# RMS statistics of the attention output: squares moved into the last head's attention steps, reciprocal roots batched over tiles

A Trainium2 kernel in Tile, reviewed for correctness before it was run.

## The reference

~~~python
import jax, jax.numpy as jnp
from jax import lax
import numpy as np
D_MODEL = 1024
BATCH = 1
SEQ = 2048
DEPTH = 1
DEC_BATCH = 8
DEC_SEQ = 16
PAST_LEN = 256
CHUNK = 64
Q_BLOCK = 128
MIX_WIDTH = D_MODEL
CONV_DIM = MIX_WIDTH // 2
ATTN_DIM = MIX_WIDTH - CONV_DIM
QK_DIM = 64
N_HEADS = ATTN_DIM // (2 * QK_DIM)
V_DIM = 2 * QK_DIM
CONV_W = 3
D_FF = 4 * D_MODEL
LN_EPS = 1e-5
ALPHA = (2 * DEPTH) ** 0.25
BETA = (8 * DEPTH) ** -0.25
QK_COLS = N_HEADS * 2 * QK_DIM
V_COLS = N_HEADS * V_DIM
IN_WIDTH = 3 * CONV_DIM + 2 * QK_COLS + V_COLS
kernel_name = "hybrid_conv_diffattn_stream_step"
def layer_norm(x, g, b):
    xf = x.astype(jnp.float32)
    mu = xf.mean(-1, keepdims=True)
    var = jnp.square(xf - mu).mean(-1, keepdims=True)
    return ((xf - mu) * lax.rsqrt(var + LN_EPS) * g.astype(jnp.float32) + b.astype(jnp.float32)).astype(x.dtype)
def rms_norm(x, g):
    xf = x.astype(jnp.float32)
    ms = jnp.square(xf).mean(-1, keepdims=True)
    return (xf * lax.rsqrt(ms + LN_EPS) * g.astype(jnp.float32)).astype(x.dtype)
def project(x, w_in):
    B, S, _ = x.shape
    z = jnp.einsum('bsd,de->bse', x, w_in)
    o1, o2, o3 = CONV_DIM, 2 * CONV_DIM, 3 * CONV_DIM
    o4, o5 = o3 + QK_COLS, o3 + 2 * QK_COLS
    gate_b = z[..., :o1]
    u = z[..., o1:o2] * z[..., o2:o3]
    q = z[..., o3:o4].reshape(B, S, N_HEADS, 2, QK_DIM)
    k = z[..., o4:o5].reshape(B, S, N_HEADS, 2, QK_DIM)
    v = z[..., o5:].reshape(B, S, N_HEADS, V_DIM)
    return gate_b, u, q, k, v
def causal_conv(u_ext, w):
    L = u_ext.shape[1] - (CONV_W - 1)
    return sum(w[j] * u_ext[:, j:j + L] for j in range(CONV_W))
def diff_attn_block(q, q_pos, k, v, k_pos, lam):
    s = jnp.einsum('bqhcd,bkhcd->bhcqk', q * (QK_DIM ** -0.5), k).astype(jnp.float32)
    mask = (k_pos[None, :] // CHUNK) <= (q_pos[:, None] // CHUNK)
    s = jnp.where(mask, s, -jnp.inf)
    p = jax.nn.softmax(s, axis=-1)
    a = p[:, :, 0] - lam * p[:, :, 1]
    return jnp.einsum('bhqk,bkhd->bqhd', a.astype(v.dtype), v)
def prompt_attention(q, k, v, lam):
    B, S = q.shape[:2]
    nb = S // Q_BLOCK
    pos = jnp.arange(S, dtype=jnp.int32)
    qb = q.reshape(B, nb, Q_BLOCK, N_HEADS, 2, QK_DIM).transpose(1, 0, 2, 3, 4, 5)
    pb = pos.reshape(nb, Q_BLOCK)
    out = lax.map(lambda a: diff_attn_block(a[0], a[1], k, v, pos, lam), (qb, pb))
    return out.transpose(1, 0, 2, 3, 4).reshape(B, S, N_HEADS, V_DIM)
def finish_layer(x, gate_b, conv_out, attn_o, lambda_init, subln_g, w_out,
                 ln1_g, ln1_b, w_ff1, w_ff2, ln2_g, ln2_b):
    B, S, _ = x.shape
    y_conv = gate_b * conv_out
    attn_o = rms_norm(attn_o, subln_g) * (1.0 - lambda_init)
    mixed = jnp.concatenate([y_conv, attn_o.reshape(B, S, ATTN_DIM)], axis=-1)
    x1 = layer_norm(ALPHA * x + jnp.einsum('bse,ed->bsd', mixed, w_out), ln1_g, ln1_b)
    hdn = jnp.square(jax.nn.relu(jnp.einsum('bsd,df->bsf', x1, w_ff1)))
    return layer_norm(ALPHA * x1 + jnp.einsum('bsf,fd->bsd', hdn, w_ff2), ln2_g, ln2_b)
def setup_inputs(seed: int = 0) -> dict:
    key = jax.random.key(seed)
    ks = jax.random.split(key, 20)
    nrm = lambda k, shp: jax.random.normal(k, shp, jnp.float32)
    col_scale = jnp.concatenate([jnp.ones((IN_WIDTH - V_COLS,), jnp.float32),
                                 jnp.full((V_COLS,), BETA, jnp.float32)])
    return {
        "x_prompt": nrm(ks[0], (BATCH, SEQ, D_MODEL)),
        "x_sample": nrm(ks[1], (DEC_BATCH, DEC_SEQ, D_MODEL)),
        "cache_k": nrm(ks[2], (DEPTH, DEC_BATCH, PAST_LEN, N_HEADS, 2 * QK_DIM)),
        "cache_v": BETA * nrm(ks[3], (DEPTH, DEC_BATCH, PAST_LEN, N_HEADS, V_DIM)),
        "state_conv": nrm(ks[4], (DEPTH, DEC_BATCH, CONV_W - 1, CONV_DIM)),
        "w_in": nrm(ks[5], (DEPTH, D_MODEL, IN_WIDTH)) * (D_MODEL ** -0.5) * col_scale,
        "conv_w": nrm(ks[6], (DEPTH, CONV_W, CONV_DIM)) * (CONV_W ** -0.5),
        "lambda_q1": 0.1 * nrm(ks[7], (DEPTH, QK_DIM)),
        "lambda_k1": 0.1 * nrm(ks[8], (DEPTH, QK_DIM)),
        "lambda_q2": 0.1 * nrm(ks[9], (DEPTH, QK_DIM)),
        "lambda_k2": 0.1 * nrm(ks[10], (DEPTH, QK_DIM)),
        "subln_g": 1.0 + 0.01 * nrm(ks[11], (DEPTH, V_DIM)),
        "w_out": nrm(ks[12], (DEPTH, MIX_WIDTH, D_MODEL)) * (MIX_WIDTH ** -0.5) * BETA,
        "ln1_g": 1.0 + 0.01 * nrm(ks[13], (DEPTH, D_MODEL)),
        "ln1_b": 0.01 * nrm(ks[14], (DEPTH, D_MODEL)),
        "w_ff1": nrm(ks[15], (DEPTH, D_MODEL, D_FF)) * (D_MODEL ** -0.5) * BETA,
        "w_ff2": nrm(ks[16], (DEPTH, D_FF, D_MODEL)) * (D_FF ** -0.5) * BETA,
        "ln2_g": 1.0 + 0.01 * nrm(ks[17], (DEPTH, D_MODEL)),
        "ln2_b": 0.01 * nrm(ks[18], (DEPTH, D_MODEL)),
    }
def reference(x_prompt, x_sample, cache_k, cache_v, state_conv, w_in, conv_w,
              lambda_q1, lambda_k1, lambda_q2, lambda_k2, subln_g, w_out,
              ln1_g, ln1_b, w_ff1, w_ff2, ln2_g, ln2_b):
    xp, xs = x_prompt, x_sample
    Bp, Sp = xp.shape[:2]
    Bs, Ss = xs.shape[:2]
    kp_l, vp_l, cp_l, ks_l, vs_l, cs_l = [], [], [], [], [], []
    for l in range(DEPTH):
        lambda_init = 0.8 - 0.6 * float(np.exp(-0.3 * l))
        lam = (jnp.exp(jnp.sum(lambda_q1[l].astype(jnp.float32) * lambda_k1[l].astype(jnp.float32)))
               - jnp.exp(jnp.sum(lambda_q2[l].astype(jnp.float32) * lambda_k2[l].astype(jnp.float32)))
               + lambda_init)
        lp = (lambda_init, subln_g[l], w_out[l], ln1_g[l], ln1_b[l], w_ff1[l], w_ff2[l], ln2_g[l], ln2_b[l])
        gb, u, q, k, v = project(xp, w_in[l])
        u_ext = jnp.concatenate([jnp.zeros((Bp, CONV_W - 1, CONV_DIM), u.dtype), u], axis=1)
        conv_out = causal_conv(u_ext, conv_w[l])
        attn_o = prompt_attention(q, k, v, lam)
        kp_l.append(k.reshape(Bp, Sp, N_HEADS, 2 * QK_DIM))
        vp_l.append(v)
        cp_l.append(u_ext[:, -(CONV_W - 1):])
        xp = finish_layer(xp, gb, conv_out, attn_o, *lp)
        gb, u, q, k, v = project(xs, w_in[l])
        u_ext = jnp.concatenate([state_conv[l].astype(u.dtype), u], axis=1)
        conv_out = causal_conv(u_ext, conv_w[l])
        k_all = jnp.concatenate(
            [cache_k[l].reshape(Bs, PAST_LEN, N_HEADS, 2, QK_DIM).astype(k.dtype), k], axis=1)
        v_all = jnp.concatenate([cache_v[l].astype(v.dtype), v], axis=1)
        q_pos = PAST_LEN + jnp.arange(Ss, dtype=jnp.int32)
        k_pos = jnp.arange(PAST_LEN + Ss, dtype=jnp.int32)
        attn_o = diff_attn_block(q, q_pos, k_all, v_all, k_pos, lam)
        ks_l.append(k.reshape(Bs, Ss, N_HEADS, 2 * QK_DIM))
        vs_l.append(v)
        cs_l.append(u_ext[:, -(CONV_W - 1):])
        xs = finish_layer(xs, gb, conv_out, attn_o, *lp)
    k_prompt = jnp.stack(kp_l, 0)
    v_prompt = jnp.stack(vp_l, 0)
    conv_prompt = jnp.stack(cp_l, 0)
    k_sample = jnp.stack(ks_l, 0)
    v_sample = jnp.stack(vs_l, 0)
    conv_sample = jnp.stack(cs_l, 0)
    return (xp, xs, k_prompt, v_prompt, conv_prompt, k_sample, v_sample, conv_sample)
_first_inputs = setup_inputs
def setup_inputs(seed=0):
    import zlib
    import numpy as np
    out = dict(_first_inputs(seed))
    spreads = {}
    factors = {'lambda_q1': 3.821,
     'lambda_k1': 5.937,
     'lambda_q2': 8.0,
     'lambda_k2': 8.0,
     'subln_g': 8.0,
     'ln1_g': 5.451,
     'ln1_b': 5.719,
     'ln2_g': 5.736,
     'ln2_b': 5.802}
    for name, (base, spread) in spreads.items():
        noise = np.random.default_rng([zlib.crc32(name.encode()), seed]).standard_normal(out[name].shape)
        drawn = base * np.exp(spread * noise) if base else spread * noise
        out[name] = __import__('jax').numpy.asarray(drawn.astype(out[name].dtype))
    for name, factor in factors.items():
        out[name] = (out[name] * factor).astype(out[name].dtype)
    return out
_narrow_inputs = setup_inputs
def setup_inputs(seed=0):
    out = dict(_narrow_inputs(seed))
    wider = {'lambda_q1': 12.0,
     'lambda_k1': 12.0,
     'lambda_k2': 4.3,
     'subln_g': 5.92,
     'ln1_g': 5.66,
     'ln1_b': 5.6,
     'ln2_g': 6.41,
     'ln2_b': 6.45}
    for name, times in wider.items():
        mean = out[name].mean()
        out[name] = (mean + times * (out[name] - mean)).astype(out[name].dtype)
    return out
_drawn_inputs = setup_inputs
def setup_inputs(seed=0):
    import zlib
    import numpy as np
    out = dict(_drawn_inputs(seed))
    spreads = {}
    factors = {}
    for name, (base, spread) in spreads.items():
        noise = np.random.default_rng([zlib.crc32(name.encode()), seed]).standard_normal(out[name].shape)
        drawn = base * np.exp(spread * noise) if base else spread * noise
        out[name] = __import__('jax').numpy.asarray(drawn.astype(out[name].dtype))
    for name, factor in factors.items():
        out[name] = (out[name] * factor).astype(out[name].dtype)
    return out
~~~

## The kernel before

This version passed the check below.

Parts that the change does not touch are left out, as marked.

~~~python
import math
from contextlib import ExitStack
import numpy as np
import concourse.bass as bass
import concourse.tile as tile
from concourse import mybir
from concourse._compat import with_exitstack
F32 = mybir.dt.float32
F32R = mybir.dt.float32r
AF = mybir.ActivationFunctionType
ALU = mybir.AluOpType
AX = mybir.AxisListType
PSUM = bass.MemoryType.PSUM
DRAM = bass.MemoryType.DRAM
P = 128
D = 1024
KT = D // P
SEQ = 2048
DB, DS = 8, 16
PAST = 256
TOK = SEQ + DB * DS
NT = TOK // P
H = 4
FF = 4096
NF = FF // P
EPS = 1e-5
ALPHA = 2.0 ** 0.25
LAMBDA_INIT = 0.8 - 0.6 * math.exp(-0.0)
NEG = -3.0e38
TILES = [NT - 1 - i for i in range(NT)]
ORDER = [TILES[i] for i in (5, 0, 6, 1, 7, 2, 8, 3, 9, 4)] + TILES[10:]
AHEAD = 2
NORMS = (2, 4, 6, 8, 10, 12)
TURNS = (5, 9, 13)
FULL = (0, 1, 2, 3)
QSCALE = 0.125
# ... lines 37 to 46 left out
def hybrid_layer(ctx: ExitStack, tc: tile.TileContext, A):
    nc = tc.nc
    def split(hi, lo, src, lo_eng, hi_eng=None):
        if hi_eng is None:
            nc.scalar.copy(hi, src)
# ... lines 52 to 58 left out
    def pool(name, bufs, **kw):
        return tc.tile_pool(name=name, bufs=bufs, reuse_waits="tile", **kw)
    const = ctx.enter_context(pool("const", 1))
    dram = ctx.enter_context(tc.tile_pool(name="scratch", bufs=1, space=DRAM))
    ident = const.tile([P, P], F32, name="ident")
    nc.gpsimd.dma_start(ident, A["ident"])
    cols = const.tile([P, 3], F32, name="cols")
# ... lines 66 to 69 left out
    ln1c = const.tile([P, 2, KT], F32, name="ln1c")
    nc.gpsimd.dma_start(ln1c, A["ln1c"])
    rsum = const.tile([P, NT, 2], F32, name="rsum")
    early, decs = ExitStack(), ExitStack()
    const = early.enter_context(pool("const2", 1))
    onesd = const.tile([P, P], F32, name="onesd")
    nc.gpsimd.memset(onesd, 1.0 - LAMBDA_INIT)
    dec_ = decs.enter_context(pool("dec", 1, side="right"))
    dmask = dec_.tile([P, P], F32, name="dmask")
    nc.gpsimd.dma_start(dmask, A["dmask"])
    cw = dec_.tile([P, 4, 3], F32, name="cw")
    nc.gpsimd.dma_start(cw, A["conv_w"])
    scst = dec_.tile([P, 4, DB, 2], F32, name="scst")
    nc.gpsimd.dma_start(scst, A["state"])
    nlam = dec_.tile([P, 1], F32, name="nlam")
    qdec = dec_.tile([P, H, 2, P], F32, name="qdec")
    nc.gpsimd.memset(qdec, 0.0)
    hist = dec_.tile([P, 4, 2], F32, name="hist")
    nc.gpsimd.memset(hist, 0.0)
    kdec = dec_.tile([P, H, P], F32, name="kdec")
    vdec = dec_.tile([P, H, P], F32, name="vdec")
    q_sc = [dram.tile([2, 2, 64, SEQ], F32, name=f"q_sc{h}") for h in range(H)]
    k_sc = [dram.tile([P, 2, SEQ], F32, name=f"k_sc{h}") for h in range(H)]
    v_sc = [dram.tile([P, 1 + (h not in FULL), SEQ // P, P], F32, name=f"v_sc{h}") for h in range(H)]
    mixd = dram.tile([NT, P, D], F32, name="mixd")
    yc = dram.tile([4, P, TOK], F32, name="yc")
    attn = dram.tile([H, P, TOK], F32, name="attn")
    x1d = dram.tile([NT, P, D], F32, name="x1d")
    FORMS = ("22", "11", "S3", "S1", "S2", "12", "S4")
    hf = [dram.tile([P, len(FORMS), 8 * P], F32, name=f"hf{p}") for p in range(FF // P // 2)]
    hodd = [dram.tile([P, P], F32, name=f"hodd{f}") for f in range(NF)]
    x1f = [{nm: dram.tile([P, 4, 384], F32, name=f"x1f{nm}{g}") for nm in ("11", "21", "T2", "T3", "T4", "T1", "22")}
           for g in range(2)]
    NAMES = ("11", "T1", "21", "T2", "T3", "T4", "22")
    PRODUCTS = tuple(zip(("11", "S1", "12", "S2", "S3", "22", "S4"), NAMES))
    def w_sources(pool, ra, rb, other=None):
        other = other or nc.gpsimd
        a11, a12, a21, a22 = ra[:, :4], ra[:, 4:], rb[:, :4], rb[:, 4:]
        S = {nm: pool.tile([P, 4, P], F32, name="w" + nm) for nm in ("S1", "S2", "S3", "S4")}
# ... lines 109 to 114 left out
    def products(N, psum, tmp, X, W, S, form, out, after=None, lead=0):
        nxt, banks = {}, {}
        def product(xn):
# ... lines 118 to 120 left out
            if not more:
                banks[key] = psum.tile([P, 512], F32, name="pf")[:, :N]
# ... lines 123 to 158 left out
    PLAIN = (("11", "S1", "12", "22"), ("S2", "S3", "S4", "22"))
    def plain(N, psum, X, W, S, place, form, out, after):
        nxt = {}
        bank = {}
        for step, xn in enumerate(("11", "21", "12", "22")):
            k, half = xn[0] == "2", int(xn[1]) - 1
            for j in range(2):
                wn = place[2 * k + j]
                if not k:
                    bank[j, half] = psum.tile([P, 512], F32, name="pf")[:, :N]
# ... lines 169 to 180 left out
    with ExitStack() as ph:
# ... lines 182 to 190 left out
        GROUPS = ((0, 320), (640, 384), (1408, 384))
        PAIRS = ((16, 17), (18, 19), (12, 13), (14, 15), (20, 21), (22, 23),
                 (4, 8), (5, 9), (0, 1), (6, 10), (7, 11), (2, 3))
        def x_quads(g):
            o, N = GROUPS[g]
            return {nm: xr.tile([P, 4, 384], F32, name="r" + nm)[:, :, :N] for nm in ("11", "21", "12", "22", "T1")}
# ... lines 197 to 206 left out
        def x_form(X, R, nm, N, pieces=4, lo_eng=None):
            hl = [xf.tile([P, 4, 384], F32R, name=f"x{'T1' if nm == '12' else nm}{p}")[:, :, :N] for p in "hl"]
# ... lines 209 to 213 left out
        def raw_w():
            return [rwp.tile([P, KT, P], F32, name="raw") for _ in range(2)]
# ... lines 216 to 220 left out
        def w_form(S, nm, pieces=4):
            hl = [wf.tile([P, 4, P], F32R, name=f"w{nm}{p}") for p in "hl"]
# ... lines 223 to 226 left out
        def lam_scalar():
            lamv = ek.tile([P, 4, 64], F32, name="lamv", tag="e2", bufs=3)
            nc.gpsimd.dma_start(lamv, A["lam"].partition_broadcast(P))
            lprod = ek.tile([P, 2, 64], F32, name="lprod", tag="e2", bufs=3)
            nc.vector.tensor_mul(lprod, lamv[:, 0::2, :], lamv[:, 1::2, :])
            lsum = ek.tile([P, 4], F32, name="lsum")
# ... lines 233 to 236 left out
        def hl_tile():
            return ek.tile([P, 2, 384], F32R, name="e2", bufs=3)
# ... lines 239 to 260 left out
        def out_v(h, o, n, npr, c):
            nc.scalar.dma_start(A["v_out"][h, :, o:o + n], c)
            ps = ps_v.tile([P, 512], F32, name="pv")
# ... lines 264 to 273 left out
            for a, w, m in runs:
# ... lines 275 to 282 left out
                if h in FULL:
                    v = ek.tile([P, 2, 384], F32, name="v", tag="e2", bufs=3)[:, 0]
# ... lines 285 to 290 left out
        def conv(ct, o, n2, C):
            N = n2 // 2
            npr = min(n2, SEQ - o)
            u = tp.tile([P, 2 + 768], F32, name="u")
# ... lines 295 to 299 left out
            y = tp.tile([P, 768], F32, name="y", bufs=2)
# ... lines 301 to 304 left out
            if npr < n2:
                v3 = lambda t, a: t[:, a:a + DB * DS].rearrange("p (b t) -> p b t", b=DB)
                nc.gpsimd.dma_start(A["conv_p"][ct], u[:, npr:npr + 2])
                ud = tp.tile([P, DB, DS + 2], F32, name="ud")
# ... lines 309 to 317 left out
        def project(g, pair, X, W, S, ys, after, place=None):
            o, N = GROUPS[g]
            C = {}
# ... lines 321 to 345 left out
            def tmp(nm):
                return tp.tile([P, 384], F32, name=nm, bufs=4 if nm == "c" else 1)[:, :N]
# ... lines 348 to 370 left out
        X, W = {}, {}
        S = sources(raws, PLAIN[0])
        N = GROUPS[0][1]
# ... lines 374 to 383 left out
        for k, (g, i) in enumerate(steps):
# ... lines 385 to 387 left out
            S = {}
            if k + 1 < len(steps):
                S = sources(nxt, place_of(steps[k + 1][1]))
            if k + 2 < len(steps):
                nxt = load_w(PAIRS[steps[k + 2][1]])
            if g < 2 and i == 2:
                R = x_quads(g + 1)
# ... lines 395 to 411 left out
            W = project(g, PAIRS[i], X, W, S, ys, after, place_of(i))
# ... lines 413 to 415 left out
            X = Y or X
    ffn, xst = ExitStack(), ExitStack()
    groups = (TILES[0:5:2] + TILES[1:5:2], TILES[5:11], TILES[11:])
    def x_forms(pool, n):
        return {nm: [pool.tile([P, 4, n * 64], F32R, name=f"x{nm}{p}") for p in "hl"]
                for nm in NAMES}
    def turn(bank, X, i, tiles):
        n = len(tiles) * 64
        c = slice(i * P, i * P + n)
        def transposed(a):
# ... lines 426 to 431 left out
            return pair
        def put(nm, src, eng):
            split(X[nm][0][:, :, c], X[nm][1][:, :, c], src, eng)
        ps = [transposed(a) for a in tiles]
# ... lines 436 to 448 left out
    NPAIR = NF // 2
    RING = 8
    loads = []
    def load_w1(p):
        raws = [rwp.tile([P, KT, P], F32, name="raw") for _ in range(2)]
# ... lines 454 to 458 left out
    def w1_form(S, nm):
        hl = [w1p.tile([P, 4, P], F32R, name=f"w{nm}{p}", tag="w" + p) for p in "hl"]
        split(*hl, S[nm], nc.vector)
        return hl
    with ExitStack() as ph:
# ... lines 464 to 474 left out
        def finish_av(av, n, h, t0):
            af = stp.tile([P, 256], F32, name="af")
            nc.scalar.copy(af[:, :n], av[:, :n])
            nc.sync.dma_start(attn[h, :, t0:t0 + n], af[:, :n])
        def decode_steps(h):
            X = {}
            def cached(b2):
                if b2 == 0:
                    X["st"] = ps_t.tile([P, 512], F32, name="pt").rearrange("p (k c b t) -> p k c b t", k=2, c=2, b=DB)
                kc = pp.tile([P, 2, PAST], F32, name="kc", tag="p")
# ... lines 485 to 490 left out
            def softmax():
                st = pp.tile([P, 512], F32, name="st", tag="p")
                nc.scalar.copy(st, X["st"].rearrange("p k c b t -> p (k c b t)"))
                nm = stp.tile([P, 2], F32, name="dnm")
                sm = stp.tile([P, 2], F32, name="dsm")
                ab = []
                for c in range(2):
                    r = slice(64 * c, 64 * c + 64)
                    s = ps_s.tile([P, 512], F32, name="s")
# ... lines 500 to 505 left out
                    pt = pp.tile([P, 512], F32, name="dp", tag="p")
# ... lines 507 to 509 left out
                cf = stp.tile([P, 2], F32, name="dcf")
# ... lines 511 to 515 left out
                at_ps = ps_t.tile([P, 512], F32, name="pt")
                for kb in range(3):
                    nc.tensor.transpose(at_ps[:, kb * P:(kb + 1) * P], ab[0][:, kb * P:(kb + 1) * P], ident)
                aT = pp.tile([P, 4, P], F32, name="daT", tag="p")
                nc.scalar.copy(aT[:, :3, :].rearrange("p k t -> p (k t)"), at_ps[:, :384])
                X["aT"] = aT
                X["av"] = ps_t.tile([P, 512], F32, name="pt")
                nc.tensor.matmul(X["av"][:, :P], vdec[:, h, :], aT[:, 2, :], start=True, stop=False)
            def values(b2):
                vc = pp.tile([P, 2, 2, P], F32, name="vc", tag="p")
# ... lines 526 to 537 left out
        def load_k(h, c):
            kt = kvp.tile([P, 2, 512], F32R, name="kt", tag="kv")
            nc.sync.dma_start(kt.bitcast(F32), k_sc[h][:, :, c * 512:c * 512 + 512])
            return kt
        def load_v(h, c):
            if h in FULL:
                vt = kvp.tile([P, 4, P], F32, name="vt", tag="kv")
                nc.sync.dma_start(vt, v_sc[h][:, 0, 4 * c:4 * c + 4, :])
                return vt
            vt = kvp.tile([P, 2, 4, P], F32R, name="vt", tag="kv")
# ... lines 548 to 555 left out
        def pair_steps(h, jp, kv):
            t0 = jp * 256
            nch = len(key_chunks((2 * jp + 2) * P))
            prob, X = {}, {}
            def start():
                aq, ql = (qp.tile([P, 2, 256], F32R, name=nm) for nm in ("aq", "ql"))
# ... lines 562 to 566 left out
                X["nm"] = stp.tile([P, 2, nch, 2], F32, name="nm", tag="nm")
                X["sm"] = stp.tile([P, 2, nch, 2], F32, name="sm", tag="sm")
            def scores(qb, ci, ko, kn, nk):
                aq, ql = X["q"]
                nm, sm = X["nm"], X["sm"]
                qsl = slice(qb * P, qb * P + P)
                ss = [ps_s.tile([P, 512], F32, name="s") for c in range(2)]
                pos = 0
                for kc_, kr, m in key_pieces(ko, kn):
                    kt = kv[kc_][0][:, :, kr:kr + m]
                    for c in range(2):
                        nc.tensor.matmul(ss[c][:, pos:pos + m], aq[:, c, qsl], kt[:, c], start=True, stop=False)
                        nc.tensor.matmul(ss[c][:, pos:pos + m], ql[:, c, qsl], kt[:, c], start=False, stop=True)
                    pos += m
                for c, s in enumerate(ss):
                    if ko + kn == nk:
                        nc.vector.memset(s[0:64, kn - 64:kn], NEG)
                    nc.vector.tensor_reduce(nm[:, qb, ci, c:c + 1], s[:, :kn], axis=AX.X, op=ALU.max, negate=True)
                    pt = pp.tile([P, 512], F32, name="p")
                    nc.scalar.activation(pt[:, :kn], s[:, :kn], AF.Exp, bias=nm[:, qb, ci, c:c + 1],
                                         accum_out=sm[:, qb, ci, c:c + 1])
                    prob[qb, ci, c] = pt
            def stats():
                nm, sm = X["nm"], X["sm"]
                cf = stp.tile([P, 2, nch, 2], F32, name="cf", tag="cf")
                X["cf"] = cf
                if nch > 1:
                    nM = stp.tile([P, 2, 2], F32, name="nM")
                    nc.vector.tensor_reduce(nM, nm.rearrange("p q k c -> p q c k"), axis=AX.X, op=ALU.min)
                    dl = stp.tile([P, 2, nch, 2], F32, name="dl", tag="dl")
# ... lines 597 to 599 left out
                    ls = stp.tile([P, 2, 2], F32, name="ls")
                    nc.vector.tensor_reduce(ls, sm.rearrange("p q k c -> p q c k"), axis=AX.X, op=ALU.add)
                    rl = stp.tile([P, 2, 2], F32, name="rl")
                    nc.vector.reciprocal(rl, ls)
                    nc.vector.tensor_scalar(rl[:, :, 1], rl[:, :, 1], nlam, None, op0=ALU.mult)
                    nc.vector.tensor_mul(cf, cf, rl.unsqueeze(2).to_broadcast([P, 2, nch, 2]))
                else:
                    nc.vector.reciprocal(cf, sm)
                    nc.vector.tensor_scalar(cf[:, :, 0, 1], cf[:, :, 0, 1], nlam, None, op0=ALU.mult)
            def scale(qb, ci, kn):
                p1 = prob[qb, ci, 1]
                nc.gpsimd.tensor_scalar(p1[:, :kn], p1[:, :kn], X["cf"][:, qb, ci, 1:2], 1.0,
                                        op0=ALU.mult, op1=ALU.mult)
            def combine(qb, ci, kn):
                p0, p1 = prob[qb, ci, 0], prob[qb, ci, 1]
                count[0] += 1
                if count[0] * 6 // 16 > (count[0] - 1) * 6 // 16:
                    nc.gpsimd.tensor_scalar(p0[:, :kn], p0[:, :kn], X["cf"][:, qb, ci, 0:1], 1.0,
                                            op0=ALU.mult, op1=ALU.mult)
                    nc.gpsimd.tensor_add(p0[:, :kn], p0[:, :kn], p1[:, :kn])
                else:
                    nc.vector.scalar_tensor_tensor(p0[:, :kn], p0[:, :kn], X["cf"][:, qb, ci, 0:1], p1[:, :kn],
                                                   op0=ALU.mult, op1=ALU.add)
            def a_block(qb, kb):
                for ci, (ko, kn) in enumerate(key_chunks((2 * jp + 1 + qb) * P)):
                    if ko <= kb * P < ko + kn:
                        return prob[qb, ci, 0][:, kb * P - ko:kb * P - ko + P]
            def transposes(g):
                last = g == jp
                pt = ps_t.tile([P, 512], F32, name="pt")
                blocks = [(0, 0), (0, 1), (1, 1)] if last else [(0, 0), (0, 1), (1, 0), (1, 1)]
                for i, (k2, qb) in enumerate(blocks):
                    nc.tensor.transpose(pt[:, i * P:(i + 1) * P], a_block(qb, 2 * g + k2), ident)
                w = len(blocks) * P
                if h in FULL:
                    a = X["a", g] = atp.tile([P, 512], F32, name="a", tag="ah")
                    nc.scalar.copy(a[:, :w], pt[:, :w])
                    return
                ah = atp.tile([P, 512], F32R, name="ah")
                al = atp.tile([P, 512], F32R, name="al")
                split(ah[:, :w], al[:, :w], pt[:, :w], nc.vector)
                X["a", g] = ah, al
            def values(g):
                if g == 0:
                    X["av"] = ps_a.tile([P, 512], F32, name="pa")
                av, last = X["av"], g == jp
                a = X["a", g]
                for k2 in range(2):
                    kb = 2 * g + k2
                    vt = kv[kb // 4][1]
                    if last and k2 == 1:
                        o, i = av[:, P:256], slice(256, 384)
                    else:
                        o, i = av[:, :256], slice(256 * k2, 256 * k2 + 256)
                    first, end = kb == 0, last and k2 == 1
                    if h in FULL:
                        nc.tensor.matmul(o, vt[:, kb % 4, :], a[:, i], start=first, stop=end)
                    else:
                        mm3(o, vt[:, 0, kb % 4, :], vt[:, 1, kb % 4, :], a[0][:, i], a[1][:, i], first, end)
            front = [(0.0, start)]
            for qb in range(2):
                nk = (2 * jp + 1 + qb) * P
                for ci, (ko, kn) in enumerate(key_chunks(nk)):
                    front.append((kn / 300.0, lambda a=(qb, ci, ko, kn, nk): scores(*a)))
            front.append((0.0, stats))
            back, done = [], set()
            for ci in range(nch):
                for qb in range(2):
                    kn = key_chunks((2 * jp + 1 + qb) * P)[ci][1]
                    back.append((0.0, lambda a=(qb, ci, kn): scale(*a)))
            back.append((0.3, lambda: None))
            def combines(g):
                for kb in (2 * g, 2 * g + 1):
                    for qb in range(2):
                        for ci, (ko, kn) in enumerate(key_chunks((2 * jp + 1 + qb) * P)):
                            if ko <= kb * P < ko + kn and (qb, ci) not in done:
                                done.add((qb, ci))
                                back.append((0.0, lambda a=(qb, ci, kn): combine(*a)))
            combines(0)
            for g in range(jp + 1 + 1):
                if g + 1 <= jp:
                    combines(g + 1)
                if g <= jp:
                    back.append((0.45, lambda g=g: transposes(g)))
                if g >= 1:
                    back.append((0.65, lambda g=g: values(g - 1)))
            back.append((0.1, lambda: finish_av(X["av"], 256, h, t0)))
            return front, back
        count = [0]
        def merge(*streams):
            streams = [s for s in streams if s]
            tot = [sum(c for c, _ in s) + 1e-6 for s in streams]
            pos, acc = [0] * len(streams), [0.0] * len(streams)
            while True:
                best = None
                for i, s in enumerate(streams):
                    if pos[i] < len(s):
                        f = (acc[i] + s[pos[i]][0] / 2) / tot[i]
                        if best is None or f < best[0]:
                            best = f, i
                if best is None:
                    return
                i = best[1]
# ... lines 703 to 707 left out
        def load_wo(j):
            raw, wh, wl = (kvp.tile([P, D], dt, name=f"wo{nm}", tag="kv")
# ... lines 710 to 712 left out
            for half in range(2):
                hs = slice(half * 512, half * 512 + 512)
                wo[j, half] = wh[:, hs], wl[:, hs]
        wc = []
        def load_wc(j):
            raw = mp_.tile([P, D], F32, name="wcraw", tag="z", bufs=3)
            nc.sync.dma_start(raw, A["w_out"][j])
            wc.append([wcp.tile([P, D], F32R, name=f"wc{nm}") for nm in "hl"])
            split(*wc[j], raw, nc.gpsimd)
        def conv_half(t):
            X = {}
            def load():
                if t == ORDER[0]:
                    for j in range(4):
                        load_wc(j)
                yt = mp_.tile([P, 4, P], F32, name="at", bufs=4)
                nc.sync.dma_start(yt, yc[:, :, t * P:(t + 1) * P].rearrange("c p t -> p c t"))
                X["z"] = mp_.tile([P, D], F32, name="z", bufs=3)
                nc.sync.dma_start(X["z"], A["x"][t])
                X["m"] = [mp_.tile([P, 4, P], F32R, name=f"m{nm}") for nm in "hl"]
                split(*X["m"], yt, nc.gpsimd)
            def part(half, j):
                if j == 0:
                    X["ps"] = ps_t.tile([P, 512], F32, name="pt")
                ps, (mh, ml) = X["ps"], X["m"]
                hs = slice(half * 512, half * 512 + 512)
                mm3(ps, mh[:, j, :], ml[:, j, :], wc[j][0][:, hs], wc[j][1][:, hs], j == 0, j == 3)
                if j == 3:
                    z = X["z"][:, hs]
                    nc.vector.scalar_tensor_tensor(z, z, ALPHA, ps, op0=ALU.mult, op1=ALU.add)
                    nc.sync.dma_start(mixd[t, :, hs], z)
            return [(0.0, load)] + [(0.64, lambda a=(half, j): part(*a)) for half in range(2) for j in range(4)]
        fill = [step for t in ORDER for step in conv_half(t)]
        nfill, spent = len(fill), 0.0
        order = [(h, jp) for h in range(H) for jp in range(7, -1, -1)]
        pend = []
        total = 1.03 * sum(jp + 2 for _, jp in order)
        for h, jp in order:
            if jp == 7:
                kv = {}
                dec = decode_steps(h)
                front, back = pair_steps(h, jp, kv)
                front.pop(0)[1]()
                for c in range(4):
                    kv[c] = [load_k(h, c)]
                for c in range(4):
                    kv[c].append(load_v(h, c))
            else:
                front, back = pair_steps(h, jp, kv)
            nd = 3 if jp in (6, 5, 4) else 0
            md, dec = dec[:nd], dec[nd:]
            spent += jp + 2
            take = min(len(fill), round(spent / total * nfill) - (nfill - len(fill)))
            mine, fill = fill[:take], fill[take:]
            merge(front, pend, mine, md)
            pend = back
            if h == H - 1 and jp in (5, 3, 2, 1):
                load_wo({5: 0, 3: 1, 2: 2, 1: 3}[jp])
        def rstd_of(pool, out, var, shape, nm, k=1.0):
            sd = pool.tile(shape, F32, name=nm + "sd")
            nc.scalar.activation(sd, var, AF.Sqrt, bias=epst, scale=k)
            nc.vector.reciprocal(out, sd)
            ve = pool.tile(shape, F32, name=nm + "ve")
            nc.vector.tensor_scalar(ve, var, -0.5 * k, -0.5 * EPS, op0=ALU.mult, op1=ALU.add)
            y2 = pool.tile(shape, F32, name=nm + "y2")
            if shape[1] == 1:
                nc.vector.scalar_tensor_tensor(y2, ve, out, out, op0=ALU.mult, op1=ALU.mult)
            else:
                nc.vector.tensor_mul(y2, out, out)
                nc.vector.tensor_mul(y2, y2, ve)
            nc.vector.scalar_tensor_tensor(out, y2, 1.5, out, op0=ALU.add, op1=ALU.mult)
        def layer_norm(pool, r, g, b, nm, norm=None, mul=None, add=None):
            st = pool.tile([P, 2, 6], F32, name=nm + "st")
            for j in range(2):
                nc.vector.bn_stats(st[:, j, :], r[:, j * 512:(j + 1) * 512])
            mv = pool.tile([P, 2], F32, name=nm + "mv")
            nc.vector.bn_aggr(mv, st)
            rs = pool.tile([P, 1], F32, name=nm + "rs")
            rstd_of(pool, rs, mv[:, 1:2], [P, 1], nm)
            if norm is None:
                nc.vector.scalar_tensor_tensor(r, r, mv[:, 0:1], g, op0=ALU.subtract, op1=ALU.mult)
                nc.vector.scalar_tensor_tensor(r, r, rs, b, op0=ALU.mult, op1=ALU.add)
                return
            if norm is nc.scalar:
                shift = pool.tile([P, 1], F32, name=nm + "sh")
                nc.vector.scalar_tensor_tensor(shift, mv[:, 0:1], -1.0, rs, op0=ALU.mult, op1=ALU.mult)
                nc.scalar.activation(r, r, AF.Identity, bias=shift, scale=rs)
            else:
                norm.tensor_scalar(r, r, mv[:, 0:1], rs, op0=ALU.subtract, op1=ALU.mult)
            mul.tensor_mul(r, r, g)
            add.tensor_add(r, r, b)
        def mix_rms(t):
            s = slice(t * P, (t + 1) * P)
            at = mp_.tile([P, 4, P], F32, name="at", bufs=4)
            nc.sync.dma_start(at, attn[:, :, s].rearrange("h p t -> p h t"))
            sq = mp_.tile([P, 4, P], F32, name="sq", tag="at", bufs=4)
            nc.scalar.activation(sq, at, AF.Square)
            mp = ps_t.tile([P, 512], F32, name="pt")
            for h in range(H):
                nc.tensor.matmul(mp[:, h:h + 1], sq[:, h, :], meand, start=True, stop=True)
            ms = mp_.tile([P, H], F32, name="ms")
            nc.vector.tensor_copy(ms, mp[:, :H])
            rms = mp_.tile([P, H], F32, name="rms")
            rstd_of(mp_, rms, ms, [P, H], "rm")
            return t, at, rms
        def mix_prep(t, at, rms):
            if ORDER.index(t) % 3 == 2:
                z = kvp.tile([P, D], F32, name="z", tag="kv")
            else:
                z = mp_.tile([P, D], F32, name="z", bufs=3)
            nc.sync.dma_start(z, mixd[t])
            bc = ps_t.tile([P, 512], F32, name="pt")
            for h in range(H):
                dg = mp_.tile([P, P], F32, name="dg", bufs=4)
                nc.vector.tensor_scalar(dg, ident, rms[:, h:h + 1], None, op0=ALU.mult)
                nc.tensor.matmul(bc[:, h * P:(h + 1) * P], onesd, dg, start=True, stop=True)
            atf = at.rearrange("p h t -> p (h t)")
            nc.vector.scalar_tensor_tensor(atf, atf, gcol, bc, op0=ALU.mult, op1=ALU.mult)
            m = [mp_.tile([P, 4, P], F32R, name=f"m{nm}") for nm in "hl"]
            split(*m, at, nc.vector)
            return z, m
        q_rms, q_prep = [], []
        merge(pend, fill, [(0.2, lambda t=t: q_rms.append(mix_rms(t))) for t in ORDER[:AHEAD + 1]]
              + [(0.9, lambda: q_prep.append(mix_prep(*q_rms.pop(0))))] * AHEAD)
        pa.close()
        decs.close()
        wsp = ffn.enter_context(pool("wsp", 1, side="right"))
# ... lines 840 to 843 left out
        gb = op.tile([P, 2, D], F32, name="gb1", bufs=1)
        nc.gpsimd.dma_start(gb[:, 0, :], A["ln1_g"].partition_broadcast(P))
        nc.gpsimd.dma_start(gb[:, 1, :], A["ln1_b"].partition_broadcast(P))
        def mix_out(t, z, m):
            for half in range(2):
                ps = ps_s.tile([P, 512], F32, name="s")
                hs = slice(half * 512, half * 512 + 512)
                for j in range(4):
                    mm3(ps, m[0][:, j, :], m[1][:, j, :], wo[j, half][0], wo[j, half][1], j == 0, j == 3)
                if t in groups[0]:
                    nc.vector.tensor_add(z[:, hs], ps, z[:, hs])
                else:
                    nc.vector.scalar_tensor_tensor(z[:, hs], ps, 1.0, z[:, hs], op0=ALU.mult, op1=ALU.add,
                                                   accum_out=rsum[:, t, half:half + 1])
            if t in groups[0]:
                layer_norm(op, z, gb[:, 0, :], gb[:, 1, :], "l1", nc.scalar, nc.vector, nc.gpsimd)
            nc.scalar.dma_start(x1d[t], z)
        X = x_forms(xtp, len(groups[0]))
        done, turned = [], 0
        banks = (p.tile([P, 512], F32, name=nm) for p, nm in ((ps_a, "pa"), (ps_t, "pt"), (ps_t, "pt"), (ps_t, "pt")) * 3)
        for i, t in enumerate(ORDER):
            if i + AHEAD + 1 < NT:
                q_rms.append(mix_rms(ORDER[i + AHEAD + 1]))
            if q_rms:
                q_prep.append(mix_prep(*q_rms.pop(0)))
            z, m = q_prep.pop(0)
            mix_out(t, z, m)
            if len(done) == 2 or turned == 2 and done:
                turn(lambda: next(banks), X, turned, done)
                done, turned = [], turned + 1
            if t in groups[0]:
                done.append(z)
            if i == 8:
                S, W = sums_w1(load_w1(0)), {}
# ... lines 878 to 880 left out
    with ffn as ph:
# ... lines 882 to 888 left out
        def ff1(n, p, X, W, S, at):
            N, w = 64 * n, n // 2 * P
            F = {nm: hp.tile([P, k, 384], F32, name="h" + nm) for nm, k in (("22", 1), ("11", 4), ("12", 2))}
            R = {"22": F["22"][:, 0], "11": F["11"][:, 0], "S3": F["11"][:, 1], "S1": F["11"][:, 2],
                 "S2": F["11"][:, 3], "12": F["12"][:, 0], "S4": F["12"][:, 1]}
            def put(nm):
                k = F[nm].shape[1]
                nc.sync.dma_start(hf[p][:, FORMS.index(nm):FORMS.index(nm) + k, at:at + w], F[nm][:, :, :w])
            def out(j, half, c, psum=False):
                nm = {(0, 0): "22", (1, 1): "11", (1, 0): "21", (0, 1): "12"}[j, half]
                r = tmp("21") if nm == "21" else R[nm][:, :N]
                nc.scalar.activation(r, c, AF.Relu)
                nc.scalar.activation(r, r, AF.Square)
                if w < N:
                    nc.sync.dma_start(hodd[p + NPAIR * j][:, 64 * half:64 * half + 64], r[:, w:N])
                if nm == "21":
                    nc.vector.tensor_sub(R["S3"][:, :w], R["11"][:, :w], r[:, :w])
                    nc.gpsimd.tensor_add(R["S1"][:, :w], r[:, :w], R["22"][:, :w])
                    nc.gpsimd.tensor_sub(R["S2"][:, :w], R["S1"][:, :w], R["11"][:, :w])
                    put("11")
                elif nm == "22":
                    put("22")
                elif nm == "12":
                    nc.vector.tensor_sub(R["S4"][:, :w], r[:, :w], R["S2"][:, :w])
                    put("12")
            def tmp(nm):
                return tp.tile([P, 384], F32, name=nm, bufs=2 if nm in ("c", "21") else 1)[:, :N]
            return products(N, ps_f, tmp, X, W, S, w1_form, out, lead=RING - len(PRODUCTS))
        def odd_prep(f):
            raw = w2p.tile([P, D], F32, name="wr", tag=f"wr{f % 2}")
            with tc.issue_after(loads[-1]):
                nc.sync.dma_start(raw, A["w_ff2"][f])
            w = [w2p.tile([P, D], F32R, name="w2" + q) for q in "hl"]
            split(*w, raw, nc.vector)
            hr = w2p.tile([P, P], F32, name="hr")
            nc.sync.dma_start(hr, hodd[f])
            h = [w2p.tile([P, P], F32R, name="h" + q) for q in "hl"]
            split(*h, hr, nc.vector)
            return h, w
        def odd_step(f, banks, h, w):
            for half in range(2):
                hs = slice(half * 512, half * 512 + 512)
                mm3(banks[half], *h, w[0][:, hs], w[1][:, hs], f == 0, f == NF - 1)
        def spare(tag):
            return w2p.tile([P, D], F32, name="xs", tag=tag)
        def norm_out(t):
            r = spare(f"wr{t % 2}")
            nc.sync.dma_start(r, x1d[t])
            nm = lnp.tile([P, 1], F32, name="mean")
            nc.vector.tensor_scalar(nm, rsum[:, t, 0:1], rsum[:, t, 1:2], -1.0 / D, op0=ALU.add, op1=ALU.mult)
            sq = tp.tile([P, D], F32, name="sq")
            var = lnp.tile([P, 1], F32, name="var")
            nc.scalar.activation(sq, r, AF.Square, bias=nm, accum_out=var)
            rs = lnp.tile([P, 1], F32, name="rs")
            rstd_of(lnp, rs, var, [P, 1], "l3", 1.0 / D)
            shift = lnp.tile([P, 1], F32, name="sh")
            nc.vector.tensor_mul(shift, nm, rs)
            nc.scalar.activation(r, r, AF.Identity, bias=shift, scale=rs)
            nc.scalar.dma_start(x1d[t], r)
        def turn_out(gi, i):
# ... lines 949 to 952 left out
            for r in (a, b):
                for g in range(2):
                    ps = ps_f.tile([P, 512], F32, name="pf")
                    for j in range(4):
                        nc.tensor.transpose(ps[:, j * P:(j + 1) * P], r[:, (4 * g + j) * P:(4 * g + j + 1) * P], ident)
                    quads.append(ps)
            c, d = spare("w2h"), spare("w2l")
            F = {"11": c[:, :512], "21": c[:, 512:], "22": d[:, :512], "T1": a[:, :512], "T2": a[:, 512:],
                 "T3": b[:, :512], "T4": b[:, 512:]}
            for nm, k, ps in zip(("11", "21", "T3", "22"), (0, 4, 0, 4), quads):
                for j in range(4):
                    js = slice(j * P, (j + 1) * P)
                    nc.scalar.activation(F[nm][:, js], ps[:, js], AF.Identity, bias=ln1c[:, 1, k + j:k + j + 1],
                                         scale=ln1c[:, 0, k + j:k + j + 1])
# ... lines 967 to 972 left out
        EARLY, LEAD = 2, 3
        hloads = []
        def h_raw(pieces):
            raw = rwp.tile([P, D], F32, name="hraw", tag="raw")
            for o, src in pieces:
                n = 1
                for k in src.shape[1:]:
                    n *= k
                dst = raw[:, o:o + n]
                if len(src.shape) == 3:
                    dst = dst.rearrange("p (k t) -> p k t", k=src.shape[1])
                hloads.append(nc.sync.dma_start(dst, src).ins)
            return raw
        slot = [0]
        def w_quarter(src):
            slot[0] += 1
            a = wsp.tile([P, 512], F32, name="wq", tag=f"wS{slot[0] % 4 + 1}")
            nc.sync.dma_start(a, src)
            return a
        PASSES = (("S1", "T1", None, 2, 1), ("S4", "22", "go", 1, 1), ("11", "11", None, 1, 0), ("S2", "T2", "go", 1, 1),
                  ("S3", "T3", "go", 2, 1), ("22", "T4", "go", 2, 0))
        chunks = [(k, p) for k in range(len(PASSES)) for p in range(NPAIR)]
        QUARTERS = {"T1": ("12", "11"), "T2": ("22",), "T3": ("22", "12"), "T4": ("21",)}
# ... lines 996 to 1000 left out
        couples = [(g[i], g[i + 3]) for g in groups for i in range(len(g) // 2)]
        odd, base, op_, obanks = groups[0][2], 0, None, None
        raws = load_w1(1)
        for gi, tiles in enumerate(groups):
            n, end = len(tiles), gi + 1 == len(groups)
            for p in range(NPAIR):
                last = p == NPAIR - 1
                S = {} if last and end else sums_w1(raws)
                if not end or p < NPAIR - 2:
                    raws = load_w1((p + 2) % NPAIR)
                if last and end:
                    early = [raws2(*c) for c in chunks[:EARLY]]
                W = ff1(n, p, X, W, S, base * P)
                if end:
                    if p == 0:
                        obanks = [ps_o.tile([P, 512], F32, name=f"po{i}") for i in range(2)]
# ... lines 1017 to 1021 left out
                if last and not end:
# ... lines 1023 to 1026 left out
                    X = x_forms(xt2, 6)
                    for nm in NAMES:
# ... lines 1029 to 1031 left out
                        split(hi, lo, raw, nc.gpsimd if nm in ("T3", "T4") else nc.vector)
                if p in TURNS and not end:
                    turn_out(gi, TURNS.index(p))
                if p in NORMS and not end:
                    k = NORMS.index(p)
                    norm_out(groups[gi + 1][k // 2 + 3 * (k % 2)])
# ... lines 1038 to 1041 left out
        def h_form(raw):
            hl = [hrp.tile([P, D], F32R, name="hr" + q) for q in "hl"]
            split(*hl, raw, nc.vector)
            return hl
        T = {}
        lc = xst.enter_context(pool("lc2", 1, side="right"))
        ttp = tst.enter_context(pool("ttp", 1, side="right"))
        def w_form(p, nm, raw):
            a = raw[0]
            if nm in ("T1", "T3"):
                b = raw[1]
                if nm == "T1":
                    T[p] = ttp.tile([P, 512], F32, name=f"t{p}")
# ... lines 1055 to 1061 left out
            hl = [w1p.tile([P, 512], F32R, name="v" + q, tag="w" + q) for q in "hl"]
# ... lines 1063 to 1065 left out
        for k in (1, 2):
            gb = lc.tile([P, 2, D], F32, name=f"gb{k}")
            for i, nm in enumerate("gb"):
                nc.gpsimd.dma_start(gb[:, i, :], A[f"ln{k}_{nm}"].partition_broadcast(P))
            gains.append((gb[:, 0, :], gb[:, 1, :]))
        gain = gains[1]
        def prep(k, p, raw):
            return h_form(raw[0]), w_form(p, PASSES[k][1], raw[1])
        ready = [prep(*c, r) for c, r in zip(chunks, early)]
        last_odd = rwp.tile([P, D], F32, name="odd", tag="raw")
# ... lines 1076 to 1086 left out
        begun = set()
        def result(i, r, half, ps, sums=None):
            t = couples[i][2 - r]
            hs = slice(half * 512, half * 512 + 512)
# ... lines 1091 to 1095 left out
        def begin(i, r, half):
            t = couples[i][2 - r]
            if t not in acc:
                acc[t] = acp.tile([P, D], F32, name=f"acc{t}")
# ... lines 1100 to 1109 left out
        for n, (k, p) in enumerate(chunks):
# ... lines 1111 to 1114 left out
            if p == 0 and go is None:
                banks = [ps_y.tile([P, 512], F32, name=f"y{i}") for i in range(8)]
# ... lines 1117 to 1128 left out
        banks = [ps_y.tile([P, 512], F32, name=f"y{i}") for i in range(8)]
        F12 = FORMS.index("12")
        def last_w(p):
            a = w_quarter(A["w_ff2"][p][:, :512])
            if p < RING:
                hl = [w1p.tile([P, 512], F32R, name="v" + q, tag="w" + q) for q in "hl"]
            else:
                hl = [wrp.tile([P, 512], F32R, name=f"z{p}{q}") for q in "hl"]
# ... lines 1137 to 1205 left out
_OUTS = {
# ... lines 1207 to 1227 left out
def kernel(**inputs):
# ... lines 1229 to 1233 left out
    for name, a in arrays.items():
        aps[name] = nc.dram_tensor(name, a.shape, mybir.dt.from_np(a.dtype), kind="ExternalInput").ap()
    for name, shape in _OUTS.items():
        aps[name] = nc.dram_tensor(name, shape, F32, kind="ExternalOutput").ap()
# ... lines 1238 to 1242 left out
~~~

## The change

The change takes the sub-layer RMS statistics out of the per-tile mixing step. While the last head is still running, `squares` loads each finished pair of token tiles, squares them on ScalarE, averages over partitions with a matmul against `meand`, and stores the results in a shared `msq`. `mix_rms` then computes the reciprocal roots for many tiles at once, replacing one short chain of VectorE and ScalarE instructions per tile. `mix_prep` is left with the load, the diagonal broadcast and the split.

~~~diff
--- before.py
+++ after.py
@@ -741,8 +741,23 @@
                     z = X["z"][:, hs]
                     nc.vector.scalar_tensor_tensor(z, z, ALPHA, ps, op0=ALU.mult, op1=ALU.add)
                     nc.sync.dma_start(mixd[t, :, hs], z)
             return [(0.0, load)] + [(0.64, lambda a=(half, j): part(*a)) for half in range(2) for j in range(4)]
+        msq = mp_.tile([P, NT, H], F32, name="msq", bufs=1)
+        rms = mp_.tile([P, NT, H], F32, name="rms", bufs=1)
+        def squares(t, n):
+            def put():
+                at = mp_.tile([P, 4, 2 * P], F32, name="z", bufs=3)[:, :, :n * P]
+                nc.sync.dma_start(at, attn[:, :, t * P:(t + n) * P].rearrange("h p t -> p h t"))
+                sq = mp_.tile([P, 4, 2 * P], F32, name="z", bufs=3)[:, :, :n * P]
+                nc.scalar.activation(sq, at, AF.Square)
+                ps = ps_t.tile([P, 512], F32, name="pt")
+                for i in range(n):
+                    for h in range(H):
+                        k = i * H + h
+                        nc.tensor.matmul(ps[:, k:k + 1], sq[:, h, i * P:(i + 1) * P], meand, start=True, stop=True)
+                nc.vector.tensor_copy(msq[:, t:t + n].rearrange("p n h -> p (n h)"), ps[:, :n * H])
+            return put
         fill = [step for t in ORDER for step in conv_half(t)]
         nfill, spent = len(fill), 0.0
         order = [(h, jp) for h in range(H) for jp in range(7, -1, -1)]
         pend = []
@@ -765,8 +780,12 @@
             take = min(len(fill), round(spent / total * nfill) - (nfill - len(fill)))
             mine, fill = fill[:take], fill[take:]
             merge(front, pend, mine, md)
             pend = back
+            if h == H - 1 and jp < 7:
+                pend.append((0.3, squares(2 * jp + 2, 2)))
+            if h == H - 1 and jp == 4:
+                pend.append((0.2, squares(NT - 1, 1)))
             if h == H - 1 and jp in (5, 3, 2, 1):
                 load_wo({5: 0, 3: 1, 2: 2, 1: 3}[jp])
         def rstd_of(pool, out, var, shape, nm, k=1.0):
             sd = pool.tile(shape, F32, name=nm + "sd")
@@ -800,41 +819,40 @@
             else:
                 norm.tensor_scalar(r, r, mv[:, 0:1], rs, op0=ALU.subtract, op1=ALU.mult)
             mul.tensor_mul(r, r, g)
             add.tensor_add(r, r, b)
-        def mix_rms(t):
-            s = slice(t * P, (t + 1) * P)
+        class Slices:
+            def __init__(self, pool):
+                self.home, self.used = pool.tile([P, 512], F32, name="rm", tag="p"), 0
+            def tile(self, shape, dtype, name):
+                self.used += shape[1]
+                return self.home[:, self.used - shape[1]:self.used]
+        def mix_rms(a, n):
+            flat = lambda x: x[:, a:a + n].rearrange("p n h -> p (n h)")
+            rstd_of(Slices(pp), flat(rms), flat(msq), [P, n * H], "rm")
+        def mix_prep(t):
             at = mp_.tile([P, 4, P], F32, name="at", bufs=4)
-            nc.sync.dma_start(at, attn[:, :, s].rearrange("h p t -> p h t"))
-            sq = mp_.tile([P, 4, P], F32, name="sq", tag="at", bufs=4)
-            nc.scalar.activation(sq, at, AF.Square)
-            mp = ps_t.tile([P, 512], F32, name="pt")
-            for h in range(H):
-                nc.tensor.matmul(mp[:, h:h + 1], sq[:, h, :], meand, start=True, stop=True)
-            ms = mp_.tile([P, H], F32, name="ms")
-            nc.vector.tensor_copy(ms, mp[:, :H])
-            rms = mp_.tile([P, H], F32, name="rms")
-            rstd_of(mp_, rms, ms, [P, H], "rm")
-            return t, at, rms
-        def mix_prep(t, at, rms):
+            nc.sync.dma_start(at, attn[:, :, t * P:(t + 1) * P].rearrange("h p t -> p h t"))
             if ORDER.index(t) % 3 == 2:
                 z = kvp.tile([P, D], F32, name="z", tag="kv")
             else:
                 z = mp_.tile([P, D], F32, name="z", bufs=3)
             nc.sync.dma_start(z, mixd[t])
             bc = ps_t.tile([P, 512], F32, name="pt")
             for h in range(H):
                 dg = mp_.tile([P, P], F32, name="dg", bufs=4)
-                nc.vector.tensor_scalar(dg, ident, rms[:, h:h + 1], None, op0=ALU.mult)
+                nc.vector.tensor_scalar(dg, ident, rms[:, t, h:h + 1], None, op0=ALU.mult)
                 nc.tensor.matmul(bc[:, h * P:(h + 1) * P], onesd, dg, start=True, stop=True)
             atf = at.rearrange("p h t -> p (h t)")
             nc.vector.scalar_tensor_tensor(atf, atf, gcol, bc, op0=ALU.mult, op1=ALU.mult)
             m = [mp_.tile([P, 4, P], F32R, name=f"m{nm}") for nm in "hl"]
             split(*m, at, nc.vector)
             return z, m
-        q_rms, q_prep = [], []
-        merge(pend, fill, [(0.2, lambda t=t: q_rms.append(mix_rms(t))) for t in ORDER[:AHEAD + 1]]
-              + [(0.9, lambda: q_prep.append(mix_prep(*q_rms.pop(0))))] * AHEAD)
+        q_prep = []
+        merge(pend, fill, [(0.2, lambda: mix_rms(2, NT - 2))] + [(0.9, lambda t=t: q_prep.append(mix_prep(t)))
+                                                                  for t in ORDER[:AHEAD]])
+        squares(0, 2)()
+        mix_rms(0, 2)
         pa.close()
         decs.close()
         wsp = ffn.enter_context(pool("wsp", 1, side="right"))
         rwp = ffn.enter_context(pool("rwp", 4, side="right"))
@@ -861,12 +879,10 @@
         X = x_forms(xtp, len(groups[0]))
         done, turned = [], 0
         banks = (p.tile([P, 512], F32, name=nm) for p, nm in ((ps_a, "pa"), (ps_t, "pt"), (ps_t, "pt"), (ps_t, "pt")) * 3)
         for i, t in enumerate(ORDER):
-            if i + AHEAD + 1 < NT:
-                q_rms.append(mix_rms(ORDER[i + AHEAD + 1]))
-            if q_rms:
-                q_prep.append(mix_prep(*q_rms.pop(0)))
+            if i + AHEAD < NT:
+                q_prep.append(mix_prep(ORDER[i + AHEAD]))
             z, m = q_prep.pop(0)
             mix_out(t, z, m)
             if len(done) == 2 or turned == 2 and done:
                 turn(lambda: next(banks), X, turned, done)
~~~

## The check

The check is the build for the chip, then a run in the instruction-level simulator with its race detector on. The run must end, and the outputs must be finite and agree with the reference within bounds. The ways it can end:

A. it passes
B. a data race: two accesses to the same memory (SBUF, PSUM or DRAM) that nothing orders, a PSUM bank conflict among them
C. a semaphore race: a wait that different increments can meet, or an increment or clear that is not ordered with a wait and can change what the wait sees
D. deadlock or hang: instructions wait on each other for ever, whether the build finds the cycle, the simulator stops, or the run times out
E. NaN or inf turns up in an output or on the way
F. wrong values: finite, but they differ from the reference by more than the check allows
G. a read of memory that was never written or still holds another tile's data, or an access out of bounds
H. the build refuses the kernel: no space, an operand or instruction that the hardware rules do not allow, or a check of the builder such as low-precision accumulation
I. the chip stops the program with an error

## The review, before the run

The main risk is the order in which the code emits the writes and reads of `msq`. Tile builds its dependencies from that order. A read traced before its write gets no read-after-write edge; the later write merely waits for the read.

**Who writes `msq`, and when.** For the last head, `pend.append((0.3, squares(2 * jp + 2, 2)))` runs after `pend = back`. The step is therefore emitted in the next merge.
- jp=6 queues tiles 14 and 15, emitted in the jp=5 merge. This continues down to jp=1, which queues tiles 4 and 5, emitted in the jp=0 merge.
- jp=0 queues tiles 2 and 3. They are emitted only in the final `merge(pend, fill, ...)`, as the last step of `pend`.
- Tile 16 is queued at jp=4 and emitted in the jp=3 merge. The decode work appears to be nine steps, three in each of the jp=6, 5 and 4 merges, so it is finished by then.
- Tiles 0 and 1 come from `squares(0, 2)()` after the final merge.

Each `squares` reads `attn` tiles whose `finish_av` was emitted earlier, so the DRAM dependency is tracked.

**Who reads `msq`.** `mix_rms(2, NT - 2)` covers tiles 2 to 16, which is 60 columns. It is the first step of the third stream in that same final merge.

**Final merge in numbers.** `merge` picks the smallest `(acc + cost/2) / tot`.
- `pend` for jp=0, assuming 256 keys form one chunk, costs 0.3 + 0.45 + 0.65 + 0.1 + 0.3 = 1.8.
- The third stream costs 0.2 + 0.9 + 0.9 = 2.0.
- The two zero-cost `scale` steps go first, at 0.
- `mix_rms` then stands at 0.1/2.0 = 0.05, ahead of the idle 0.3 step at 0.15/1.8 = 0.083. The remaining `fill` cannot delay it.
- `squares(2, 2)` stands at 1.65/1.8 = 0.917.

So `mix_rms(2, NT - 2)` is traced well before the step that writes `msq[:, 2:4]`. In `rstd_of`, both the `Sqrt` activation and the `tensor_scalar` for `ve` read all 60 columns. Eight of them (tiles 2 and 3, four heads) have never been written, and no memset covers them.

The `msq` slot already exists because other columns were written. Those eight columns hold either fresh memory or bytes of an earlier phase's tile. Reordering cannot help, since the late `tensor_copy` is a write-after-read against this read. Nothing recomputes rms for tiles 2 and 3: the second call is `mix_rms(0, 2)`. The range that would be ready at this point is 4 to 16.

**Slots of tag `z` (3).** `mix_prep` for ORDER[0] and ORDER[1] (tiles 11 and 16) holds two slots past the final merge. `squares(2, 2)` needs two, so its `sq` waits until `mix_out(11)` frees one. Tile 11 is not in `groups[0]`, so that `mix_out` needs only `m`, `z`, `wo`, an `s` bank and `rsum`, none of which depends on `sq`. The scheduler can run it first, so this is tight but not a cycle. During attention, one convolution `z` plus `at` and `sq` makes exactly three.

**PSUM.** Each mean matmul is a single `start=True, stop=True` into its own column, so cleared bits lose nothing. The copy follows all of them. Later `pt` tiles wait in tag order, and `mix_out(11)` uses none.

**Shapes and space.** `[P, 4, 2 * P]` is 4 KiB per partition, the same as the other `z` tiles. `msq` and `rms` take 272 bytes each. `Slices` hands out 3 × 60 = 180 of 512 columns. `flat(...)` merges contiguous dimensions. `rms[:, t, h:h+1]` is a valid per-partition scalar.

**Numerics.** The formula is unchanged, and the `shape[1] == 1` branch is correctly skipped.

**Least trusted place:** `mix_rms(2, NT - 2)` inside the final merge. A refused read is likelier than a plain NaN, and this phase's SBUF probably held projection tiles before.

A 4%, B 2%, C 1%, D 6%, E 11%, F 2%, G 71%, H 2%, I 1%

Forecast: G

## The result

The version read memory that it had not written, or went out of bounds.

~~~text
RuntimeError: Attempt to read data for sbuf tensor msq_6146 (id: 1057) accessed memory that's potentially conflicting with
  - x11l_4054 (line 208, id: 720)
~~~

## The repair

A later version passed the same check. Against the failing version:

~~~diff
--- before.py
+++ after.py
@@ -776,21 +776,21 @@
                 front, back = pair_steps(h, jp, kv)
             nd = 3 if jp in (6, 5, 4) else 0
             md, dec = dec[:nd], dec[nd:]
             spent += jp + 2
             take = min(len(fill), round(spent / total * nfill) - (nfill - len(fill)))
             mine, fill = fill[:take], fill[take:]
             merge(front, pend, mine, md)
             pend = back
             if h == H - 1 and jp < 7:
-                pend.append((0.3, squares(2 * jp + 2, 2)))
-            if h == H - 1 and jp == 4:
-                pend.append((0.2, squares(NT - 1, 1)))
+                pend.insert(len(pend) // 4, (0.3, squares(2 * jp + 2, 2)))
+            if h == H - 1 and jp == 3:
+                pend.insert(len(pend) // 2, (0.2, squares(NT - 1, 1)))
             if h == H - 1 and jp in (5, 3, 2, 1):
                 load_wo({5: 0, 3: 1, 2: 2, 1: 3}[jp])
         def rstd_of(pool, out, var, shape, nm, k=1.0):
             sd = pool.tile(shape, F32, name=nm + "sd")
             nc.scalar.activation(sd, var, AF.Sqrt, bias=epst, scale=k)
             nc.vector.reciprocal(out, sd)
             ve = pool.tile(shape, F32, name=nm + "ve")
             nc.vector.tensor_scalar(ve, var, -0.5 * k, -0.5 * EPS, op0=ALU.mult, op1=ALU.add)
             y2 = pool.tile(shape, F32, name=nm + "y2")
@@ -842,20 +842,23 @@
                 dg = mp_.tile([P, P], F32, name="dg", bufs=4)
                 nc.vector.tensor_scalar(dg, ident, rms[:, t, h:h + 1], None, op0=ALU.mult)
                 nc.tensor.matmul(bc[:, h * P:(h + 1) * P], onesd, dg, start=True, stop=True)
             atf = at.rearrange("p h t -> p (h t)")
             nc.vector.scalar_tensor_tensor(atf, atf, gcol, bc, op0=ALU.mult, op1=ALU.mult)
             m = [mp_.tile([P, 4, P], F32R, name=f"m{nm}") for nm in "hl"]
             split(*m, at, nc.vector)
             return z, m
         q_prep = []
-        merge(pend, fill, [(0.2, lambda: mix_rms(2, NT - 2))] + [(0.9, lambda t=t: q_prep.append(mix_prep(t)))
-                                                                  for t in ORDER[:AHEAD]])
+        def mix_first(t):
+            return 0.9, lambda: q_prep.append(mix_prep(t))
+        mid = len(pend) // 2
+        pend[mid:mid] = [(0.2, lambda: mix_rms(2, NT - 2))] + [mix_first(t) for t in ORDER[:AHEAD]]
+        merge(pend, fill)
         squares(0, 2)()
         mix_rms(0, 2)
         pa.close()
         decs.close()
         wsp = ffn.enter_context(pool("wsp", 1, side="right"))
         rwp = ffn.enter_context(pool("rwp", 4, side="right"))
         w1p = ffn.enter_context(pool("w1p", RING, side="right"))
         xtp = xst.enter_context(pool("xtp", 1, side="right"))
         op = ph.enter_context(pool("op", 2))
~~~

## Which parts matter

Each of these was run through the same check:

- only the part of the repair at lines 785 to 787 (from `pend.append((0.3, squares(2 * jp + 2, 2)))`) of the failing version: read memory that it had not written, or went out of bounds, as before
- only the part of the repair at lines 851 to 852 (from `merge(pend, fill, [(0.2, lambda: mix_rms(2, NT - 2))] + [(0.9, lambda `) of the failing version: read memory that it had not written, or went out of bounds, as before

## Why

**Cause.** Three places combine.
- `pend.append((0.3, squares(2 * jp + 2, 2)))` puts the step that writes `msq` for a tile pair at the end of the next pending list.
- `merge(pend, fill, [(0.2, lambda: mix_rms(2, NT - 2))] + ...)` puts the reader of tiles 2 to 16 at the head of a different stream.
- `merge` orders two streams only by their cost fractions. It knows nothing of which step feeds which.

**Order of events.** For jp = 6 to 1 of the last head, the queued `squares` are emitted in the following jp's merge, which covers tiles 14 and 15 down to 4 and 5. Tile 16 goes out in the jp=3 merge. The step queued at jp=0 is `squares(2, 2)`, and the final merge is the only one left to emit it.

Take one key chunk for 256 keys. The jp=0 list is then two `scale` steps, the 0.3 idle step, two `combine` steps, one `transposes` (0.45), one `values` (0.65) and the finish (0.1). With `squares(2, 2)` at the end the total is 1.8. The third stream totals 2.0.

`mix_rms(2, NT - 2)` scores 0.1/2.0 = 0.05 and goes ahead of the idle step at 0.15/1.8 = 0.083. `squares(2, 2)` scores 1.65/1.8 = 0.917. The read is therefore traced first, and the later write can only wait for it.

`rstd_of` reads 60 columns of `msq`. The 8 columns of tiles 2 and 3 are still unwritten there. Their bytes belong to `x11l`, a projection tile from line 208 (`x_form`). The simulator refuses such a read, and the message names `msq` against `x11l`. The message gives neither the instruction nor the columns; those follow from the trace above. The `Sqrt` activation is the first reader in code order.

**Repair.** Two edits work together.
- `pend.insert(len(pend) // 4, ...)` puts `squares(2, 2)` at index 2 of the 8 jp=0 steps.
- `pend[mid:mid] = ...` moves `mix_rms(2, NT - 2)` into the same list. With 9 entries `mid` is 4, so it stands after index 2.

`merge` keeps the order inside a stream, so the write is now always traced before the read and Tile can order the two. This is a cure: every column of tiles 2 to 16 is written first.

**Each part alone fails, and the arithmetic agrees.**
- Insert only: `squares(2, 2)` scores 0.15/1.8 = 0.083, still behind `mix_rms` at 0.05.
- Splice only: `squares(2, 2)` is last of 9 and `mix_rms` goes in at index 4, still ahead of it.

**Lines that have nothing to do with it.** Moving tile 16 from `jp == 4` to `jp == 3` is not what puts the write of `msq` before its read, since both points come before the final merge. For that order, the new position of the insert matters only at jp=0. `mix_first` only rebuilds the old entries. None of these was run separately.

**Not settled.** The part runs do not say which tensor their message named. An alternative such as `mix_rms(4, NT - 4)` here, with tiles 0 to 3 done after `squares(0, 2)()`, is not run.

## On a chip

It would do harm: nothing orders the write of `msq[:, 2:4]` before the read, so `rms` for tiles 2 and 3 would come from leftover bytes and would not be recomputed, and the attention part of those 256 prompt tokens would be scaled wrongly. This rests on the code; no run on a chip is shown.

## The review in hindsight

The review was right in both letter and cause. The deciding step was to follow the one queued `squares` step that no later jp's merge emits: "They are emitted only in the final `merge(pend, fill, ...)`, as the last step of `pend`." It then scored both streams, 0.05 for `mix_rms` against 0.917 for the writer, and so found the read traced before the write.

It also closed the usual escape by noting that the second call is `mix_rms(0, 2)`, so nothing refreshes tiles 2 and 3. Its guesses that a refused read was likelier than NaN, and that projection tiles had held that memory, match the refusal and the `x11l` in the message.

It worked from the assumption of one chunk for 256 keys, with `key_chunks` not printed, and said so. Both part runs came out as that count predicts. No real flaw shows in the argument that decided the forecast.

## What to carry to other kernels

When producer and consumer steps are emitted by a cost-driven interleaver, follow the last producer queued and check that it is traced before the first reader; within one merge call, only steps of the same stream are sure to keep their order. When a per-item computation becomes one batched read over a range, list which items have been written at that point and look hardest at the item from the last trip. A dependency tracker that works from code order cannot order a read after a write that is traced later. Moving only one of the two steps may leave the order as wrong as before; both part runs here still failed the check, and the arithmetic gives that order for each.
